# A change to a kernel

A Trainium2 kernel in Tile. Each change is traced through the code before it is run; then its result is given, and at the end why.

## The inputs

From the reference program:

~~~python
D_MODEL = 1024
BATCH = 1
SEQ = 256
DEPTH = 1
CHUNK = 64
Q_BLOCK = 128
MEM_LEN = 256
EPS = 1e-6
DA_HEADS = 4
DA_QK_DIM = D_MODEL // 16
DA_V_DIM = 2 * DA_QK_DIM
DA_QK_COLS = DA_HEADS * 2 * DA_QK_DIM
DA_WIDTH = DA_HEADS * DA_V_DIM
GLA_HEADS = 4
GLA_K_DIM = D_MODEL // 16
GLA_V_DIM = D_MODEL // 8
GLA_QK_COLS = GLA_HEADS * GLA_K_DIM
GLA_WIDTH = GLA_HEADS * GLA_V_DIM
GLA_GATE_RANK = 16
GLA_TAU = 16.0
MIX_WIDTH = DA_WIDTH + GLA_WIDTH
IN_WIDTH = 2 * DA_QK_COLS + DA_WIDTH + 2 * GLA_QK_COLS + 2 * GLA_WIDTH + GLA_GATE_RANK
CROSS_HEADS = 4
CROSS_DIM = D_MODEL // CROSS_HEADS
N_GROUPS = 4
EXPERTS_PER_GROUP = 8
N_EXPERTS = N_GROUPS * EXPERTS_PER_GROUP
TOP_K = 2
D_EXPERT = D_MODEL // 2
EXPERT_BLOCK = 128
HEAD_DIM = 64
MOBA_HEADS = 8
MOBA_BLOCK = 256
MOBA_TOPK = 3
MOBA_Q_CHUNK = 8
DSA_HEADS = 8
DSA_TOPK = 256
DSA_Q_CHUNK = 16
IDX_HEADS = 8
IDX_DIM = 64
X_HEADS = 4
X_HEAD_DIM = 128
ROPE_THETA = 10000.0
RMS_EPS = 1e-6
N_BRANCH = 3
NEG_INF = -jnp.inf
def setup_inputs(seed=0):
    out = dict(first_inputs(seed))
    for name, value in second_inputs(seed + 1).items():
        if name != "x":
            out[name + "_2"] = value
    return out
def setup_inputs(seed=0):
    import zlib
    import numpy as np
    out = dict(_drawn_inputs(seed))
    spreads = {}
    factors = {'da_q_norm': 3.73,
     'lambda_k2': 5.096,
     'da_out_norm': 2.812,
     'gla_gate_b': 3.104,
     'gla_out_norm': 3.799,
     'norm_cross': 8.0,
     'norm_mem': 8.0,
     'cross_q_norm': 8.0,
     'cross_k_norm': 6.621,
     'b_group': 8.0,
     'b_expert': 4.527,
     'g_in_2': 7.54,
     'b_merge_2': 8.0,
     'g_mem_2': 8.0,
     'g_final_2': 2.67}
    for name, (base, spread) in spreads.items():
        noise = np.random.default_rng([zlib.crc32(name.encode()), seed]).standard_normal(out[name].shape)
        drawn = base * np.exp(spread * noise) if base else spread * noise
        out[name] = __import__('jax').numpy.asarray(drawn.astype(out[name].dtype))
    for name, factor in factors.items():
        out[name] = (out[name] * factor).astype(out[name].dtype)
    return out
~~~

## The kernel

This version passes the check below. Parts that the changes do not touch are left out, as marked.

~~~python
from contextlib import ExitStack, nullcontext
import numpy as np
import concourse.bass as bass
import concourse.tile as tile
from concourse import mybir
from concourse._compat import with_exitstack
F32 = mybir.dt.float32
F32R = mybir.dt.float32r
BF = mybir.dt.bfloat16
I32 = mybir.dt.int32
U8 = mybir.dt.uint8
OP = mybir.AluOpType
AF = mybir.ActivationFunctionType
AX = mybir.AxisListType
P = 128
T = 256
D = 1024
PSUM = bass.MemoryType.PSUM
NEG = -1e30
LAM_INIT = 0.8 - 0.6
PRIO = 400
V_MIX, V_CROSS, V_MEM, V_FFN, V_IN2, V_MEM2, V_MERGE = 0, 8, 16, 24, 32, 40, 48
V_DAQ, V_DAK, V_DAO, V_GLAO, V_CQ, V_CK = 72, 73, 74, 75, 76, 78
NVEC = 80
C_ID, C_U, C_IOTA, C_ROW, C_ONE, C_COS, C_SIN, C_CAUS = 0, 128, 256, 320, 321, 449, 577, 705
NCST = 961
M_TRI, M_BLK, M_MSK, M_PAIR = 0, 384, 640, 896
NMX = 898
def shape_constants():
# ... lines 30 to 32 left out
    same = (i[:, None] // 64) == (i[None, :] // 64)
    L = (same & (i[:, None] <= i[None, :])).astype(np.float32)
# ... lines 35 to 58 left out
def tile_layers(ctx: ExitStack, tc: tile.TileContext, A, out, dbg=None, upto=99):
    nc = tc.nc
    V, S, PE, G, SP = nc.vector, nc.scalar, nc.tensor, nc.gpsimd, nc.sync
    R1, R2, R3, UT, K2A, K2B = 5, 6, 1, 8, 26, 31
    REUSE = dict(reuse_waits="tile")
    const = ctx.enter_context(tc.tile_pool(name="const", bufs=1))
    small = ctx.enter_context(tc.tile_pool(name="small", bufs=4))
    ring1 = ctx.enter_context(tc.tile_pool(name="ring1", bufs=1))
    utp = ctx.enter_context(tc.tile_pool(name="utp", bufs=1))
    wspf = ctx.enter_context(tc.tile_pool(name="wspf", bufs=1))
    pmm = ctx.enter_context(tc.tile_pool(name="pmm", bufs=4, space=PSUM))
    psm = ctx.enter_context(tc.tile_pool(name="psm", bufs=4, space=PSUM))
    st = {"ring2": None, "n": 0, "floor": 10 ** 9}
    ORDER = "222222uuuu11111uuu3u"
    def unit(dt=F32):
        if st["ring2"] is None:
            return ring1.tile([P, 2048], dt, tag="w1", name="w1", bufs=R1)
        r = ORDER[st["n"] % len(ORDER)]
        st["n"] += 1
        if r == "u":
            return ut((P, 2048), dt)
        if r == "1":
            return ring1.tile([P, 2048], dt, tag="w1", name="w1", bufs=R1)
        if r == "2":
            return st["ring2"].tile([P, 2048], dt, tag="w2", name="w2", bufs=R2)
        return st["ring3"].tile([P, 2048], dt, tag="w3", name="w3", bufs=R3)
    def mmp(shape=(P, 512)):
        return pmm.tile(list(shape), F32, tag="mm", name="mm")
    def smp(shape=(P, 512)):
        return psm.tile(list(shape), F32, tag="sm", name="sm")
    def tiny(n, dt=F32):
        return small.tile([P, n], dt, tag=f"t{n}", name=f"t{n}", bufs=8 if n < 32 else 3)
    def k2(shape=(P, 512), dt=F32):
        return st["k2"].tile(list(shape), dt, tag="k2", name="k2")
    def ut(shape=(P, 2048), dt=F32, name="ut"):
        return utp.tile(list(shape), dt, tag="ut", name=name, bufs=UT)
    def dump(name, ap):
        if dbg is not None and name in dbg:
            SP.dma_start(dbg[name], ap)
    def open_layer(n, k2n, wn):
        st["wsp"] = tc.alloc_tile_pool(name="wsp" + n, bufs=wn, **REUSE)
        st["k2"] = tc.alloc_tile_pool(name="k2" + n, bufs=k2n, **REUSE)
    def close_layer():
        for k in ("k2", "wsp"):
            st[k].release()
    def w_units(W, c0, n, k0, nd, dmas=1):
        us = []
        for k in range(k0, k0 + nd, 4):
            u = unit()
            v = u[:, :4 * n].rearrange("p (d n) -> p d n", d=4)
            c = 4 // dmas
            for i in range(0, 4, c):
                SP.dma_start(v[:, i:i + c], W[(k + i) * P:(k + i + c) * P, c0:c0 + n].rearrange("(d p) n -> p d n", p=P))
            us.append(v)
        return us
    h = const.tile([P, 2, D], F32, name="h")
    cst = const.tile([P, NCST], F32, name="cst")
# ... lines 116 to 120 left out
        for tt in range(2):
            SP.dma_start(h[:, tt, b * 512:(b + 1) * 512], A["x"][tt * P:(tt + 1) * P, b * 512:(b + 1) * 512])
        us += w_units(A["w_in"], 0, 512, 4 * b, 4, 2)
    mx = tc.alloc_tile_pool(name="mx", bufs=1, **REUSE)
    vec_r = mx.tile([NVEC, P], F32, name="vec_r")
# ... lines 126 to 128 left out
    cstm = mx.tile([P, NMX], F32, name="cstm")
    wgr = mx.tile([P, 128], F32, name="wgr")
    gw = mx.tile([16, 256], F32, name="gw")
    gb = mx.tile([P, 256], F32, name="gb")
    wrt = mx.tile([P, 320], F32, name="wrt")
    brt = const.tile([P, 40], F32, name="brt")
    lamv = mx.tile([P, 4, 64], F32, name="lamv")
    ident = cst[:, C_ID:C_ID + P]
    tri = cstm[:, M_TRI:M_TRI + 384]
    ones = cst[:, C_ONE:C_ONE + P]
    iota = cst[:, C_IOTA:C_IOTA + 32]
    iota1 = cst[:, C_IOTA + 32:C_IOTA + 64]
    U = cst[:, C_U:C_U + P]
    vec = const.tile([P, NVEC], F32, name="vec")
# ... lines 143 to 145 left out
    hb = const.tile([P, 26], F32, name="hb")
# ... lines 147 to 149 left out
    junk_a = const.tile([P, 512], BF, name="junk_a")
    def col(i):
        return vec[:, i:i + 1]
# ... lines 153 to 170 left out
    def rsqrt2(x):
        y, q = tiny(2), tiny(2)
        V.tensor_scalar(y.bitcast(I32), x.bitcast(I32), -0.5, float(0x5f3759df), op0=OP.mult, op1=OP.add)
        for f in (3.0, 12.0, 768.0):
            for c in range(2):
                s = slice(c, c + 1)
                V.scalar_tensor_tensor(q[:, s], y[:, s], y[:, s], x[:, s], op0=OP.mult, op1=OP.mult)
            for c in range(2):
                s = slice(c, c + 1)
                V.scalar_tensor_tensor(y[:, s], q[:, s], f, y[:, s], op0=OP.subtract, op1=OP.mult)
        return y
    def row_ms(src):
        p = tiny(4)
        for b in range(2):
            S.activation(junk_a, src(0, b), AF.Square, scale=1 / 32, accum_out=p[:, 2 * b:2 * b + 1])
            V.scalar_tensor_tensor(junk_a, src(1, b), 1 / 1024, src(1, b), op0=OP.mult, op1=OP.mult,
                                   accum_out=p[:, 2 * b + 1:2 * b + 2])
        return p
    def row_stats(p):
        ss, ev = tiny(2), tiny(2)
        V.scalar_tensor_tensor(ss, p[:, 0:2], 1e-6, p[:, 2:4], op0=OP.add, op1=OP.add)
        G.tensor_scalar(ev, ss, 1e-6, None, op0=OP.mult)
        return rsqrt(ss, 1.0, 2, 0.0), ev
    def rows4(t=None):
        if t is not None:
            return lambda tt, b: t[:, tt, b * 512:(b + 1) * 512]
        ts = [[k2() for _ in range(2)] for _ in range(2)]
        return lambda tt, b: ts[tt][b]
    def load_rows(src):
        r = rows4()
        for tt in range(2):
            for b in range(2):
                SP.dma_start(r(tt, b), src[tt * P:(tt + 1) * P, b * 512:(b + 1) * 512])
        return r
    hss = {}
    def residual(ps, blk):
        for tt in range(2):
            hs = h[:, tt, blk * 512:(blk + 1) * 512]
            V.tensor_tensor(hs, ps[tt], hs, op=OP.add)
        if blk == 0:
            hss["p"] = tiny(4)
        for tt in range(2):
            S.activation(junk_a[:, :512], h[:, tt, blk * 512:(blk + 1) * 512], AF.Square, scale=1 / 32,
                         accum_out=hss["p"][:, 2 * blk + tt:2 * blk + tt + 1])
    def h_rs():
        ss = tiny(2)
        V.scalar_tensor_tensor(ss, hss["p"][:, 0:2], 1e-6, hss["p"][:, 2:4], op0=OP.add, op1=OP.add)
        return rsqrt2(ss)
    def scaled(xn, src, rs):
        for b in range(2):
            V.tensor_scalar(xn(0, b), src(0, b), rs[:, 0:1], None, op0=OP.mult)
            S.activation(xn(1, b), src(1, b), AF.Copy, scale=rs[:, 1:2])
        return xn
    def evac_split(hi, lo, ps, g=None):
        if g is None:
            S.activation(hi, ps, AF.Copy)
            V.tensor_tensor(lo, ps, hi.bitcast(F32), op=OP.subtract)
        else:
            st["ev"] = (S.activation(hi, ps, AF.Copy, scale=g),
                        V.scalar_tensor_tensor(lo, ps, g, hi.bitcast(F32), op0=OP.mult, op1=OP.subtract))
    def ut_pair():
        return ut((P, 8, T), F32R, "uh"), ut((P, 8, T), F32R, "ul")
    def feature_major(xn, v0, pair=None, qs=range(4)):
        uh, ul = pair or ut_pair()
        for q in qs:
            ps = smp((P, 2, T))
            for tt in range(2):
                for dd in range(2):
                    d = 2 * q + dd
                    PE.transpose(ps[:, dd, tt * P:(tt + 1) * P], xn(tt, d // 4)[:, d % 4 * P:(d % 4 + 1) * P], ident)
            for dd in range(2):
                d = 2 * q + dd
                evac_split(uh[:, d], ul[:, d], ps[:, dd], col(v0 + d))
        return uh, ul
    hsrc = rows4(h)
    def w_split(src, fill):
        d, n = src.shape[1:]
        if fill:
            wh = wspf.tile([P, d * n], F32R, tag="whf", name="whf", bufs=2)
            wl = wspf.tile([P, d * n], F32R, tag="wlf", name="wlf", bufs=2)
        else:
            wh = st["wsp"].tile([P, d * n], F32R, tag="whm", name="whm")
            wl = st["wsp"].tile([P, d * n], F32R, tag="wlm", name="wlm")
        wh = wh.rearrange("p (d n) -> p d n", d=d)
        wl = wl.rearrange("p (d n) -> p d n", d=d)
        with tc.high_priority(offset=0 if fill else max(0, min(PRIO, tc.cur_priority - st["floor"]))):
# ... lines 257 to 266 left out
        at = 0
# ... lines 268 to 290 left out
        def __init__(self, uT, W, c0, form):
            self.a, self.form, self.ps, self.k = (uT, W, c0), form, None, 0
            self.us = w_units(W, c0, 512, 0, 8)
        def run(self, n=8):
            n = min(n, 8 - self.k)
            self.ps = gemm(*self.a, 512, self.form, fill=1, ps=self.ps, part=(self.k, n), us=self.us)
            self.k += n
    def gemm_res(uT, W, then=None, halves=(0, 1)):
        ps = [None, None]
        for half in halves:
            for blk in range(2):
                ps[blk] = gemm(uT, W, blk * 512, 512, "A", ps=ps[blk], part=(4 * half, 4),
                               ends=(4 * halves[0], 4 * halves[1] + 3))
        for blk in range(2):
            residual(ps[blk], blk)
            if then:
                then(blk)
    W_IN = A["w_in"]
# ... lines 309 to 318 left out
    msk = mx.tile([P, 256], U8, name="msk")
# ... lines 320 to 326 left out
    grT = mx.tile([16, T], F32, name="grT")
    V.tensor_copy(grT, gps[:16, :T])
    zps = smp((P, 2, 256))
    for tt in range(2):
        PE.matmul(zps[:, tt], grT[:, tt * P:(tt + 1) * P], gw, start=True, stop=True)
    z, az = k2((P, 2, 256)), k2((P, 2, 256))
    for tt in range(2):
        V.scalar_tensor_tensor(z[:, tt], zps[:, tt], rs1[:, tt:tt + 1], gb, op0=OP.mult, op1=OP.add)
    V.scalar_tensor_tensor(az, z, -1.0, z, op0=OP.mult, op1=OP.max)
    S.activation(az, az, AF.Exp, scale=-1.0)
    S.activation(az, az, AF.Ln, bias=1.0)
    la = k2((P, 2, 256))
    V.scalar_tensor_tensor(la, z, 0.0, az, op0=OP.min, op1=OP.subtract)
# ... lines 340 to 344 left out
        V.tensor_scalar(dqT[f], dqps[f], col(V_DAQ), None, op0=OP.mult)
# ... lines 346 to 354 left out
    for tt in range(2):
# ... lines 356 to 361 left out
    V.tensor_scalar(sc_q, rq, 0.125, None, op0=OP.mult)
    V.tensor_scalar(ns_q, rq, -0.125, None, op0=OP.mult)
    Ex = ut((P, 4, 2, T), name="Ex")
    for tt in range(2):
# ... lines 366 to 375 left out
        for tt in range(2):
            V.tensor_tensor(kn_[tt], dkps[tt].rearrange("p (a b) -> p a b", a=8),
                            rk[:, 8 * tt:8 * tt + 8, None].to_broadcast([P, 8, 64]), op=OP.mult)
    Ub, ones_b = const.tile([P, P], BF, name="Ub"), const.tile([P, P], BF, name="ones_b")
# ... lines 380 to 385 left out
    def mem_T():
        mT.extend(feature_major(memx, V_MEM))
        mst.extend(row_stats(row_ms(memx)))
# ... lines 389 to 392 left out
    def mem_gemm(i, n=8):
        if i not in mf:
            mf[i] = Filler(mT, A["w_ckv"], i * 512, "A")
        mf[i].run(n)
    def mem_keys(blk):
        ps = mf[blk].ps
        ss4 = tiny(4)
        mkn[blk] = kn_ = [k2((P, 2, 256)) for _ in range(2)]
        for tt in range(2):
            S.activation(kn_[tt].rearrange("p a b -> p (a b)"), ps[tt], AF.Copy)
        for tt in range(2):
            for hh in range(2):
                S.activation(junk_a[:, :256], kn_[tt][:, hh], AF.Square, accum_out=ss4[:, 2 * tt + hh:2 * tt + hh + 1])
        rk = rsqrt(ss4, 1.0 / 256, 4, mst[1])
        for tt in range(2):
            G.tensor_tensor(kn_[tt], kn_[tt], rk[:, 2 * tt:2 * tt + 2, None].to_broadcast([P, 2, 256]), op=OP.mult)
    def mem_keys_T(blk):
        kn_ = mkn[blk]
        for hh in range(2):
            pt = smp((P, 2, T))
            for tt in range(2):
                for cc in range(2):
                    PE.transpose(pt[:, cc, tt * P:(tt + 1) * P], kn_[tt][:, hh, cc * P:(cc + 1) * P],
                                 ident)
            for cc in range(2):
                S.activation(kT[2 * blk + hh][:, cc], pt[:, cc], AF.Copy, scale=col(V_CK + cc))
    def mem_values(blk):
        ps = mf[2 + blk].ps
        if blk == 0:
            vvs.append(ut((P, 4, 512), name="vv"))
        for tt in range(2):
            S.activation(vvs[0][:, 2 * tt + blk], ps[tt], AF.Copy, scale=mst[0][:, tt:tt + 1])
    dkT = []
    for tt in range(2):
# ... lines 427 to 430 left out
        S.activation(x, ps, AF.Copy, scale=col(V_DAK))
        dkT.append(x)
    R1t = mx.tile([P, T], F32, name="R1t")
    ps = smp((P, 2, P))
    for tt in range(2):
# ... lines 436 to 439 left out
    lt = mx.tile([P, 64], F32, name="lt")
# ... lines 441 to 445 left out
    nlam = const.tile([P, 1], F32, name="nlam")
# ... lines 447 to 485 left out
    def diff_pT(tt):
        pT = []
        for kt in range(tt + 1):
            ps = smp((P, 4, P))
            for hd in range(4):
                PE.transpose(ps[:, hd], smt[tt][hd][0][:, kt * P:(kt + 1) * P], ident)
            p = k2((P, 4, P))
            S.activation(p, ps, AF.Copy)
            pT.append(p)
        pTd.append(pT)
# ... lines 496 to 500 left out
    V.scalar_tensor_tensor(gq, qps[0], 0.125, Rb, op0=OP.mult, op1=OP.mult)
    V.tensor_tensor(gk, qps[1], Rb, op=OP.mult)
    for o, x, e in ((qp, gq, e_pos), (qn, gq, e_neg), (qr, gq, e_run), (kn, gk, e_neg), (kp, gk, e_pos), (kd, gk, e_end)):
        V.tensor_tensor(o, x, e, op=OP.mult)
    gv = [k2() for _ in range(2)]
    vps2 = gemm(u1, W_IN, 2048, 512, "A")
    for tt in range(2):
        S.activation(gv[tt], vps2[tt], AF.Copy, scale=rs1[:, tt:tt + 1])
    diff_scores(1)
    aT = [k2((P, 4, P)) for _ in range(2)]
    for tt in range(2):
# ... lines 512 to 514 left out
        for hp in range(2):
            for w, (kk, qq) in enumerate(((kn, qp), (kp, qn))):
                for r in range(2):
                    rs_ = slice(64 * r, 64 * r + 64)
                    PE.matmul(pss[r][:, w, hp], kk[rs_, hp, tsl], qq[rs_, hp, tsl], start=True, stop=True)
        for r in range(2):
            for w in range(2):
                V.copy_predicated(aT[tt][:, r::2], msk[:, None, w * P:(w + 1) * P].to_broadcast([P, 2, P]), pss[r][:, w])
    kdT = k2((P, 2, 2, P))
    for tt in range(2):
        ps = smp((P, 2, P))
        for f in range(2):
            PE.transpose(ps[:, f], kd[:, f, tt * P:(tt + 1) * P], ident)
        S.activation(kdT[:, tt], ps, AF.Copy)
    mem_T()
    dv = [k2() for _ in range(2)]
    dps = gemm(u1, W_IN, 1024, 512, "A")
    for tt in range(2):
        S.activation(dv[tt], dps[tt], AF.Copy, scale=rs1[:, tt:tt + 1])
    diff_pT(0)
    state = [None]
    for c in range(3):
        rs_ = slice(64 * (c % 2), 64 * (c % 2) + 64)
        ps = smp((P, 2, P))
        for hp in range(2):
            for r in range(2):
                PE.matmul(ps[64 * r:64 * r + 64, hp], kdT[rs_, c // 2, hp, 64 * r:64 * r + 64],
                          gv[c // 2][rs_, (2 * hp + r) * P:(2 * hp + r + 1) * P], start=True, stop=True)
        s = k2((P, 2, P))
        if c == 0:
# ... lines 545 to 554 left out
    for tt in range(2):
        o = k2((P, 4, P))
        pss = [smp((P, 2, P)) for _ in range(2)]
        for hp in range(2):
            for r in range(2):
                hd = 2 * hp + r
                PE.matmul(pss[r][:, hp], aT[tt][:, hd], gv[tt][:, hd * P:(hd + 1) * P], start=True, stop=True)
            for cc in range(2):
                c = 2 * tt + cc
                for r in range(2) if c else ():
                    rs_ = slice(64 * r, 64 * r + 64)
                    PE.matmul(pss[r][64 * cc:64 * cc + 64, hp], qr[rs_, hp, c * 64:c * 64 + 64], state[c][rs_, hp],
                              start=False, stop=True, skip_group_check=True)
        for r in range(2):
            V.tensor_copy(o[:, r::2], pss[r])
# ... lines 570 to 583 left out
    for tt in range(2):
# ... lines 585 to 588 left out
        for hd in range(4):
            S.activation(junk_a[:, :P], ps[:, hd], AF.Square, scale=r8s[tt][:, hd, 0:1],
                         accum_out=ss4[:, 4 * tt + hd:4 * tt + hd + 1])
        dps4.append(ps)
    gt = []
    for tt in range(2):
        t = k2()
        S.activation(t, gps2[tt], AF.Tanh, scale=hr1[:, tt:tt + 1])
        V.scalar_tensor_tensor(t, t, 1.0, gps2[tt], op0=OP.add, op1=OP.mult)
        gt.append(t)
    for tt in range(2):
# ... lines 600 to 606 left out
    for tt in range(2):
# ... lines 608 to 615 left out
    def cat(b, src, g, tt):
        ps = smp((P, 4, P))
        for hd in range(4):
            PE.transpose(ps[:, hd], src[:, hd], ident)
        sl = (slice(None), slice(4 * b, 4 * b + 4), slice(tt * P, (tt + 1) * P))
        evac_split(ch[sl], cl[sl], ps, g)
    ch, cl = ut_pair()
    for tt in range(2):
        cat(1, og[tt], hb[:, 25:26], tt)
    for tt in range(2):
        cat(0, da[tt], hb[:, 24:25], tt)
    uc = []
    def uc_half(b):
        uc[:] = feature_major(hsrc, V_CROSS, uc or None, range(2 * b, 2 * b + 2))
    gemm_res((ch, cl), A["w_o"], uc_half, (1, 0))
    dump("h1", h)
# ... lines 632 to 651 left out
    for hd in range(4):
        for tt in range(2):
            PE.matmul(rq_ps[:, tt, hd:hd + 1], sq[hd][:, tt * P:(tt + 1) * P], ones[:, :1], start=True, stop=True)
    rq = rsqrt(rq_ps.rearrange("p a b -> p (a b)"), 1.0 / 256, 8, evc)
    sc_q, ns_q = tiny(8), tiny(8)
# ... lines 657 to 662 left out
    for hp in range(2):
        for tt in range(2):
# ... lines 665 to 673 left out
            for hh in range(2):
                j = 2 * hp + hh
                S.activation(e[:, hh], ps[:, hh], AF.Exp, bias=nb[:, hh:hh + 1],
                             scale=sc_q[:, 4 * tt + j:4 * tt + j + 1], accum_out=s2[:, hh:hh + 1])
            V.reciprocal(r2, s2)
            for hh in range(2):
# ... lines 680 to 684 left out
    for hd in range(4):
        ps = smp((P, 2, T))
        for tt in range(2):
            for mt in range(2):
                PE.transpose(ps[:, mt, tt * P:(tt + 1) * P], pt_in[hd][tt][:, mt * P:(mt + 1) * P], ident)
        p = wspf.tile([P, 2, T], F32, tag="whf", name="p", bufs=2)
        S.activation(p, ps, AF.Copy)
        ps = smp((P, 2, T))
        for dc in range(2):
# ... lines 694 to 699 left out
    lps = []
    def by_chunk(t):
        v = t.rearrange("p t (b f k) -> p t b k f", b=2, k=4)
        return lambda tt, d: v[:, tt, d // 4, d % 4]
    def rows_T(xfT, x, b):
        for q in range(2 * b, 2 * b + 2):
            ps = smp((P, 2, T))
            for tt in range(2):
                for dd in range(2):
                    d = 2 * q + dd
                    PE.transpose(ps[:, dd, tt * P:(tt + 1) * P], x(tt, d), ident)
            S.activation(xfT[:, 2 * q], ps[:, 0], AF.Copy, scale=col(V_FFN + 2 * q))
            V.tensor_scalar(xfT[:, 2 * q + 1], ps[:, 1], col(V_FFN + 2 * q + 1), None, op0=OP.mult)
    def logits(b):
        rows_T(xfT, by_chunk(h), b)
        if b == 0:
            lps.append(smp((P, 2, 40)))
        for d in range(4 * b, 4 * b + 4):
            for tt in range(2):
                PE.matmul(lps[0][:, tt], xfT[:, d, tt * P:(tt + 1) * P], wrt[:, d * 40:(d + 1) * 40], start=d + tt == 0,
                          stop=d == 7, skip_group_check=True)
    gemm_res((oh, ol), A["w_co"], logits)
    dump("h2", h)
    close_layer()
    mx.release()
    if upto <= 2:
        return
    moeb = tc.alloc_tile_pool(name="moeb", bufs=1, **REUSE)
    st["ring3"] = tc.alloc_tile_pool(name="ring3", bufs=1, **REUSE)
    st["ring2"] = tc.alloc_tile_pool(name="ring2", bufs=1, **REUSE)
    def mt(shape, name, dt=F32):
        return moeb.tile([P] + list(shape), dt, name=name)
    def bc(ap, n):
        return ap[:, :, None].to_broadcast([P, 2, n])
    xnt = mt([2, D], "xn")
    rs = row_stats(hss["p"])[0]
    for b in range(2):
        for tt in range(2):
            S.activation(rows4(xnt)(tt, b), hsrc(tt, b), AF.Copy, scale=rs[:, tt:tt + 1])
    xn = by_chunk(xnt)
    lg = mt([2, 40], "lg")
    for tt in range(2):
        V.scalar_tensor_tensor(lg[:, tt], lps[0][:, tt], rs[:, tt:tt + 1], brt, op0=OP.mult, op1=OP.add)
    vals, vale = mt([2, 8], "vals"), mt([2, 8], "vale")
    G.memset(vals, 3e38)
    G.memset(vale, 3e38)
    pen, mle, ml2 = mt([2, 8], "pen"), mt([2, 32], "mle"), mt([2, 32], "ml2")
    V.tensor_reduce(vals[:, :, 0:1], lg[:, :, :4], axis=AX.X, op=OP.max)
    for tt in range(2):
        V.match_replace(pen[:, tt], vals[:, tt], lg[:, tt, :8], 1e37)
    V.tensor_scalar(pen, pen, 1e36, NEG, op0=OP.is_lt, op1=OP.mult)
    V.tensor_tensor(mle.rearrange("p a (g e) -> p a g e", g=4), lg[:, :, 8:].rearrange("p a (g e) -> p a g e", g=4),
                    pen[:, :, :4, None].to_broadcast([P, 2, 4, 8]), op=OP.add)
    top = mt([2, 8], "top")
    for tt in range(2):
        V.max(top[:, tt], mle[:, tt])
    V.tensor_copy(vale[:, :, :2], top[:, :, :2])
    for tt in range(2):
        V.match_replace(ml2[:, tt], vale[:, tt], mle[:, tt], 1e37)
    M = mt([2, 32], "M", BF)
    V.tensor_scalar(M, ml2, 1e36, None, op0=OP.is_gt)
    pps = smp((P, 2, 32))
    PE.matmul(pps[:, 0], Ub, M[:, 0], start=True, stop=True)
    PE.matmul(pps[:, 1], ones_b, M[:, 0], start=True, stop=False)
    PE.matmul(pps[:, 1], Ub, M[:, 1], start=False, stop=True)
    pos, over = mt([2, 32], "pos"), mt([2, 32], "over")
    V.scalar_tensor_tensor(pos, pps, 1.0, M, op0=OP.add, op1=OP.mult)
    sel = {}
    def gather(q, half):
        if half == 0:
            Dm = moeb.tile([P, 2, 4, 32], F32, tag="Dm", name="Dm", bufs=2)
            for tt in range(2):
                V.tensor_tensor(Dm[:, tt], iota1[:, None, :].to_broadcast([P, 4, 32]),
                                pos[:, tt, 4 * q:4 * q + 4, None].to_broadcast([P, 4, 32]), op=OP.is_equal)
            sel[q] = (Dm, moeb.tile([P, 8, P], F32, tag="xg", name="xg", bufs=2))
        Dm, xg = sel[q]
        ps = smp((P, 4, P))
        for dd in range(4):
            for tt in range(2):
                PE.matmul(ps[:, dd], xn(tt, 4 * half + dd), Dm[:, tt].rearrange("p e s -> p (e s)"),
                          start=tt == 0, stop=tt == 1)
        for dd in range(4):
            d = 4 * half + dd
            if dd % 2:
                S.activation(xg[:, d], ps[:, dd], AF.Copy, scale=col(V_FFN + d))
            else:
                V.tensor_scalar(xg[:, d], ps[:, dd], col(V_FFN + d), None, op0=OP.mult)
    gather(0, 0)
    eg, se, pg = mt([2, 4], "eg"), mt([2], "se"), mt([2], "pg")
    V.tensor_tensor(eg, lg[:, :, :4], vals[:, :, 0:1].to_broadcast([P, 2, 4]), op=OP.subtract)
    S.activation(eg, eg, AF.Exp)
    V.tensor_reduce(se, eg, axis=AX.X, op=OP.add)
    gate, den = mt([2, 32], "gate"), mt([2], "den")
    V.tensor_tensor(gate, mle, vale[:, :, 0:1].to_broadcast([P, 2, 32]), op=OP.subtract)
    S.activation(gate, gate, AF.Exp)
    V.tensor_tensor(gate, gate, M, op=OP.mult)
    V.tensor_reduce(den, gate, axis=AX.X, op=OP.add)
    V.tensor_tensor(den, den, se, op=OP.mult)
    V.reciprocal(pg, den)
    V.tensor_tensor(gate, gate, bc(pg, 32), op=OP.mult)
    V.tensor_scalar(over, pos, 32.5, None, op0=OP.is_gt)
    V.tensor_tensor(over, over, gate, op=OP.mult)
    cps = smp((P, 64))
    for tt in range(2):
        PE.matmul(cps[:32, 0:1], M[:, tt], ones_b[:, :1], start=tt == 0, stop=tt == 1)
    flag = moeb.tile([32, 1], F32, name="flag")
    V.tensor_scalar(flag, cps[:32, 0:1], 32.5, None, op0=OP.is_gt)
    cps = smp((P, 64))
    PE.matmul(cps[:32, 0:1], U[:32, :32], flag, start=True, stop=True)
    ohr = moeb.tile([32, 32], F32, name="ohr")
    V.tensor_scalar(ohr, iota[:32], cps[:32, 0:1], flag, op0=OP.is_equal, op1=OP.mult)
    cps = smp((P, 64))
    PE.matmul(cps[:1, :32], cst[:32, C_ROW:C_ROW + 1], ohr, start=True, stop=True)
    PE.matmul(cps[:1, 32:33], flag, ones[:32, :1], start=True, stop=True)
    lst = moeb.tile([1, 33], I32, name="lst")
    V.tensor_copy(lst, cps[:1, :33])
    loads, loaded = [], []
    def chained():
        return tc.issue_after(st["dma"].ins) if 0 < len(loaded) < len(ORDER) else nullcontext()
    def add_gu(q, k):
        def go(g, j):
            u = unit().rearrange("p (d n) -> p d n", d=4)
            with chained():
                st["dma"] = SP.dma_start(u, A[g][4 * q + j, 4 * k * P:(4 * k + 4) * P, :].rearrange("(p d) n -> p d n", p=P))
            return [u]
        loads.extend([lambda g=g, j=j: go(g, j) for g in ("w_e_gate", "w_e_up") for j in range(4)])
    def add_dn(q, k, fine):
        W = A["w_e_down"]
        def go(j):
            u = unit().rearrange("p (c n) -> p c n", c=2)
            with chained():
                st["dma"] = SP.dma_start(u, W[4 * q + j, 2 * k * P:2 * (k + 1) * P, :].rearrange("(p c) n -> p c n", p=P))
            return [u]
        def go_fine():
            us = [unit().rearrange("p (c n) -> p c n", c=2) for _ in range(4)]
            for cc in range(2):
                for b in range(2):
                    for j in range(4):
                        SP.dma_start(us[j][:, cc, b * 512:(b + 1) * 512],
                                     W[4 * q + j, 2 * k * P:2 * (k + 1) * P, b * 512:(b + 1) * 512]
                                     .rearrange("(p c) n -> p c n", p=P)[:, cc])
            return us
        loads.extend([go_fine] if fine else [lambda j=j: go(j) for j in range(4)])
    for q in range(8):
        for k in range(2):
            add_gu(q, k)
        for k in range(2):
            add_dn(q, k, fine=q == 7 and k == 1)
    def fetch(n):
        while len(loaded) < n:
            loaded.extend(loads.pop(0)())
    def weights(n):
        st["i"] += n
        fetch(st["i"])
        return loaded[st["i"] - n:st["i"]]
    st["i"] = 0
    fetch(len(ORDER))
    def silu_mul(o, gp, up, t):
        S.activation(t, gp, AF.Tanh, scale=0.5)
        V.scalar_tensor_tensor(t, t, 1.0, gp, op0=OP.add, op1=OP.mult)
        V.scalar_tensor_tensor(o, t, 0.5, up, op0=OP.mult, op1=OP.mult)
    def experts(q):
        Dm, xg = sel[q]
        gp, up = mmp(), mmp()
        for k in range(2):
            for g, ps in enumerate((gp, up)):
                us = weights(4)
                for dd in range(4):
                    d = 4 * k + dd
                    for j in range(4):
                        PE.matmul(ps[32 * j:32 * j + 32], xg[:, d, 32 * j:32 * j + 32], us[j][:, dd],
                                  start=d == 0, stop=d == 7, tile_position=(0, 32 * j))
                if q == 0 and k == g == 0:
                    gather(0, 1)
            if q < 7:
                gather(q + 1, k)
        t = wspf.tile([P, 512], F32, tag="whf", name="mt", bufs=2)
        silu_mul(t, gp, up, t)
        t4 = t.rearrange("p (k f c) -> p k c f", k=2, c=2)
        ps = smp((P, 4, P))
        for c in range(4):
            PE.transpose(ps[:, c], t4[:, c // 2, c % 2], ident)
        hT = moeb.tile([P, 4, P], F32, tag="hT", name="hT", bufs=1)
        S.activation(hT, ps, AF.Copy)
        V.tensor_tensor(Dm, Dm, gate[:, :, 4 * q:4 * q + 4, None].to_broadcast([P, 2, 4, 32]), op=OP.mult)
        ps = smp((P, 2, P))
        for tt in range(2):
            PE.transpose(ps[:, tt], Dm[:, tt].rearrange("p e s -> p (e s)"), ident)
        DT = moeb.tile([P, 2, P], F32, tag="DT", name="DT", bufs=1)
        V.tensor_copy(DT, ps)
        dn = [mmp(), mmp()]
        for k in range(2):
            us = weights(4)
            for cc in range(2):
                c = 2 * k + cc
                for b in range(2):
                    for j in range(4):
                        PE.matmul(dn[b][32 * j:32 * j + 32], hT[:, c, 32 * j:32 * j + 32],
                                  us[j][:, cc, b * 512:(b + 1) * 512], start=c == 0, stop=c == 3, tile_position=(0, 32 * j))
        o = [wspf.tile([P, 512], F32, tag="wlf", name="eo", bufs=2) for _ in range(2)]
        S.activation(o[0], dn[0], AF.Copy)
        S.activation(o[1][:, :256], dn[1][:, :256], AF.Copy)
        V.tensor_copy(o[1][:, 256:], dn[1][:, 256:])
        for b in range(2):
            ps = []
            for tt in range(2):
                ps.append(smp())
                PE.matmul(ps[tt], DT[:, tt], o[b], start=True, stop=True)
            if q == 7:
                residual(ps, b)
                u2r[:] = feature_major(hsrc, V_IN2, u2r or None, range(2 * b, 2 * b + 2))
            else:
                for tt in range(2):
                    hs = h[:, tt, b * 512:(b + 1) * 512]
                    V.tensor_tensor(hs, ps[tt], hs, op=OP.add)
    def overflow():
        xfT = ut((P, 8, T), name="xfo")
        ow = moeb.tile([P, 2, 512], F32, tag="xg", name="ow", bufs=2)
        hd_ = [wspf.tile([P, 2, T], F32, tag="wlf", name="eo", bufs=2) for _ in range(2)]
        for t in [xfT, ow] + hd_:
            G.memset(t[:, 0, :1], 0.0)
        n_over = nc.values_load(lst[0:1, 32:33], min_val=0, max_val=15)
        with tc.For_i(0, n_over, 1) as i:
            e = nc.values_load(lst[0:1, bass.ds(i, 1)], min_val=0, max_val=31)
            for b in range(2):
                rows_T(xfT, xn, b)
            gc = mt([2], "gc")
            V.tensor_copy(gc, over[:, :, bass.ds(e, 1)].rearrange("p a b -> p (a b)"))
            pss = [[mmp((P, 2, T)) for _ in range(2)] for _ in range(2)]
            for g, W in enumerate((A["w_e_gate"], A["w_e_up"])):
                for k in range(4):
                    SP.dma_start(ow, W[bass.ds(e, 1), (k // 2) * 512:(k // 2) * 512 + 512, :]
                                 .rearrange("o (p d) n -> p (o d) n", p=P)[:, k % 2 * 2:k % 2 * 2 + 2])
                    for dd in range(2):
                        d = 2 * k + dd
                        for c in range(4):
                            PE.matmul(pss[g][c // 2][:, c % 2], ow[:, dd, c * P:(c + 1) * P], xfT[:, d],
                                      start=d == 0 and c % 2 == 0, stop=d == 7, skip_group_check=True)
            for f in range(2):
                silu_mul(hd_[f], pss[0][f], pss[1][f], hd_[f])
            dn = [[mmp() for _ in range(2)] for _ in range(2)]
            for c in range(4):
                SP.dma_start(ow, A["w_e_down"][bass.ds(e, 1), c * P:(c + 1) * P, :].rearrange("o p (b n) -> p (o b) n", b=2))
                for tt in range(2):
                    for b in range(2):
                        PE.matmul(dn[tt][b], hd_[c // 2][:, c % 2, tt * P:(tt + 1) * P], ow[:, b], start=c == 0, stop=c == 3)
            for tt in range(2):
                for b in range(2):
                    hs = h[:, tt, b * 512:(b + 1) * 512]
                    V.scalar_tensor_tensor(hs, dn[tt][b], gc[:, tt:tt + 1], hs, op0=OP.mult, op1=OP.add)
    m2 = {}
    def mem2_in():
        t = ut((P, 2, D))
        for tt in range(2):
            SP.dma_start(t[:, tt], A["mem_2"][tt * P:(tt + 1) * P])
        m2["x"] = rows4(t)
    def mem2_T():
        m2["T"] = feature_major(scaled(m2["x"], m2["x"], row_stats(row_ms(m2["x"]))[0]), V_MEM2)
    xkv = []
    def mem2_k():
        xkv.append(ut((P, 4, 512), name="xkv"))
        ps = gemm(m2["T"], A["w_mem_kv_2"], 0, 512, "B", fill=1)
        for f in range(2):
            S.activation(xkv[0][:, f], ps[f].rearrange("p a b -> p (a b)"), AF.Copy)
    def mem2_v():
        ps = gemm(m2["T"], A["w_mem_kv_2"], 512, 512, "A", fill=1)
        for tt in range(2):
            S.activation(xkv[0][:, 2 + tt], ps[tt], AF.Copy)
    u2r = []
    for q in range(8):
        experts(q)
        if 1 < q < 6:
            (mem2_in, mem2_T, mem2_k, mem2_v)[q - 2]()
        if q == 0:
            fetch(st["i"] + 12)
            overflow()
    dump("h3", h)
    xkT = [xkv[0][:, f].rearrange("p (a b) -> p a b", a=2) for f in range(2)]
    xv = [xkv[0][:, 2 + tt] for tt in range(2)]
    st["ring2"].release()
    st["ring3"].release()
    st["ring2"] = None
    moeb.release()
    if upto <= 3:
        return
    open_layer("b", K2B, 2)
    W2 = A["w_in_2"]
    rs2 = row_stats(hss["p"])[0]
    u2 = feature_major(scaled(rows4(), hsrc, rs2), V_IN2)
    trig = k2((P, 2, 2, 64))
    for tt in range(2):
        V.tensor_scalar(trig[:, 0, tt], cst[:, C_COS + 64 * tt:C_COS + 64 * tt + 64], rs2[:, tt:tt + 1], None, op0=OP.mult)
        V.tensor_scalar(trig[:, 1, tt], cst[:, C_SIN + 64 * tt:C_SIN + 64 * tt + 64], rs2[:, tt:tt + 1], None, op0=OP.mult)
    def rope(o, ps, tt, late=False):
        n = ps.shape[1]
        cos = trig[:, 0, tt] if late else cst[:, C_COS + 64 * tt:C_COS + 64 * tt + 64]
        sin = trig[:, 1, tt] if late else cst[:, C_SIN + 64 * tt:C_SIN + 64 * tt + 64]
        cos, sin = (t[:, None, :].to_broadcast([P, n, 64]) for t in (cos, sin))
        a, b = k2((P, n, 64)), k2((P, n, 64))
        V.tensor_tensor(a, ps, cos, op=OP.mult)
        V.tensor_tensor(b, ps, sin, op=OP.mult)
        V.tensor_tensor(o[:, :, :32], a[:, :, :32], b[:, :, 32:], op=OP.add)
        V.tensor_tensor(o[:, :, 32:], a[:, :, 32:], b[:, :, :32], op=OP.add)
    def heads(ps):
        return ps.rearrange("p (a b) -> p a b", b=64)
    def roped_T(c0):
        ps = gemm(u2, W2, c0, 512, "A")
        r = []
        for tt in range(2):
            o = k2((P, 8, 64))
            rope(o, heads(ps[tt]), tt)
            r.append(pairs_T(o))
        return r
    def pairs_T(o):
        pt = smp((P, 4, P))
        for p in range(4):
            PE.transpose(pt[:, p], o[:, 2 * p:2 * p + 2].rearrange("p a b -> p (a b)"), ident)
        x = k2((P, 4, P))
        S.activation(x, pt, AF.Copy)
        return x
    ps0 = gemm(u2r, W2, 4096, 320, "A")
# ... lines 1021 to 1023 left out
    for tt in range(2):
        o, ik2 = k2((P, 8, 64)), k2((P, 2, 64))
        rope(o[:, :5], heads(ps0[tt][:, :320]), tt, True)
        rope(o[:, 5:8], heads(ps1[tt][:, :192]), tt, True)
        rope(ik2[:, :1], heads(ps1[tt][:, 192:256]), tt, True)
        V.tensor_copy(ik2[:, 1], ik2[:, 0])
        w = tiny(8)
# ... lines 1031 to 1038 left out
    for tt in range(2):
        nk = (tt + 1) * P
        acc = accs[tt]
        for p0 in range(0, 4, 4 // (tt + 1)):
            n = 4 // (tt + 1)
            pss = [smp((P, n, nk)) for _ in range(2)]
            for p in range(n):
                for r in range(2):
                    rs_ = slice(64 * r, 64 * r + 64)
                    PE.matmul(pss[r][:, p], iqT[tt][rs_, p0 + p], ikT[rs_, :nk], start=True, stop=True)
            for r in range(2):
                rl = k2((P, n, nk))
                S.activation(rl, pss[r], AF.Relu)
                for p in range(n):
# ... lines 1053 to 1055 left out
                    else:
                        V.scalar_tensor_tensor(acc, rl[:, p], wq[tt][:, g:g + 1], acc, op0=OP.mult, op1=OP.add)
        V.tensor_tensor(acc, acc, cst[:, C_CAUS + 256 - nk:C_CAUS + 256], op=OP.add)
    def top64(tt, n):
        for _ in range(n):
            t8 = tiny(8)
            V.max(t8, accs[tt])
            V.match_replace(accs[tt], t8, accs[tt], -3e38)
    def top_mask(tt):
        nk = (tt + 1) * P
        V.tensor_scalar(dmask[tt], accs[tt], -2e38, NEG, op0=OP.is_ge, op1=OP.mult)
        V.tensor_tensor(dmask[tt], dmask[tt], cst[:, C_CAUS + 256 - nk:C_CAUS + 256], op=OP.min)
    def gate_T(c0):
        ps = gemm(u2, W2, c0, 512, "B")
        r = []
        for f in range(2):
            t = k2((P, 2, T))
            S.activation(t, ps[f], AF.Tanh, scale=0.5)
            V.scalar_tensor_tensor(t, t, 1.0, ps[f], op0=OP.add, op1=OP.mult)
            r.append(t)
        return r
    def split4(ps2, sg):
        yh = [k2((P, 2, T), F32R) for _ in range(2)]
        yl = [k2((P, 2, T), F32R) for _ in range(2)]
        for f in range(2):
            y = k2((P, 2, T))
            V.scalar_tensor_tensor(y, ps2[f], 0.5, sg[f], op0=OP.mult, op1=OP.mult)
            S.activation(yh[f], y, AF.Copy)
            V.tensor_tensor(yl[f], y, yh[f].bitcast(F32), op=OP.subtract)
        return yh, yl
    class Chunks:
        def __init__(self, ts):
            self.ts = ts
        def __getitem__(self, ix):
            p, d = ix[0], ix[1]
            return self.ts[d // 2][(p, d % 2) + tuple(ix[2:])]
    def attend(qT, kT, v, masks):
        pT = [[None] * 2 for _ in range(2)]
        for tt in range(2):
# ... lines 1095 to 1098 left out
            for p0 in range(0, 4, n):
                pss = [smp((P, n, nk)) for _ in range(2)]
                for p in range(n):
                    for kt in range(tt + 1):
                        for r in range(2):
                            rs_ = slice(64 * r, 64 * r + 64)
                            PE.matmul(pss[r][:, p, kt * P:(kt + 1) * P], qT[tt][rs_, p0 + p], kT[kt][rs_, p0 + p],
                                      start=True, stop=True)
                for r in range(2):
                    x = k2((P, n, nk))
                    for p in range(n):
                        hd = 2 * (p0 + p) + r
                        V.tensor_tensor_reduce(x[:, p], pss[r][:, p], masks[tt], 1.0, -3e38, OP.add, OP.max, m8[:, hd:hd + 1])
                        V.tensor_scalar(nb[:, hd:hd + 1], m8[:, hd:hd + 1], -0.125, None, op0=OP.mult)
                        S.activation(x[:, p], x[:, p], AF.Exp, bias=nb[:, hd:hd + 1], scale=0.125,
                                     accum_out=s8[:, hd:hd + 1])
                        V.reciprocal(r8[:, hd:hd + 1], s8[:, hd:hd + 1])
                        V.tensor_scalar(x[:, p], x[:, p], r8[:, hd:hd + 1], None, op0=OP.mult)
                        e[hd] = x[:, p]
            for kt in range(tt + 1):
                pT[tt][kt] = []
                for hh in range(2):
# ... lines 1121 to 1123 left out
                    x = k2((P, 4, P))
                    S.activation(x, pt, AF.Copy)
                    pT[tt][kt].append(x)
        ys = []
# ... lines 1128 to 1139 left out
    def plain(c0):
        ps = gemm(u2, W2, c0, 512, "A")
        r = []
        for tt in range(2):
            x = k2()
            S.activation(x, ps[tt], AF.Copy)
            r.append(x)
        return r
    uacc = ut((P, 8, T), name="uacc")
    def branch(i, y, W, blk, first):
        gp = gemm(u2, W2, 5704 + i * D + blk * 512, 512, "B")
        tg = []
        for f in range(2):
            t = k2((P, 2, T))
            for cc in range(2):
                S.activation(t[:, cc], gp[f][:, cc], AF.Tanh, scale=0.5,
                             bias=hb[:, 8 * i + 4 * blk + 2 * f + cc:8 * i + 4 * blk + 2 * f + cc + 1])
            tg.append(t)
# ... lines 1158 to 1171 left out
    top64(1, 2)
    caus = [cst[:, C_CAUS + 128:C_CAUS + 256], cst[:, C_CAUS:C_CAUS + 256]]
    ym = split4(attend(mqT, mkT, mv, caus), mg)
    dqT = roped_T(2048)
# ... lines 1176 to 1178 left out
    for tt in range(2):
# ... lines 1180 to 1185 left out
    for f in range(2):
        S.activation(xqT[f], ps[f], AF.Copy)
    xgt = gate_T(5192)
    e = [[None] * 2 for _ in range(4)]
    isc = float(128.0 ** -0.5)
    for tt in range(2):
        m4, s4, nb, r4 = tiny(4), tiny(4), tiny(4), tiny(4)
        for f in range(2):
            ps = smp((P, 2, T))
            for hh in range(2):
                PE.matmul(ps[:, hh], xqT[f][:, hh, tt * P:(tt + 1) * P], xkT[f][:, hh], start=True, stop=True)
            c2 = slice(2 * f, 2 * f + 2)
            V.tensor_reduce(m4[:, c2], ps, axis=AX.X, op=OP.max)
            V.tensor_scalar(nb[:, c2], m4[:, c2], -isc, None, op0=OP.mult)
            x = k2((P, 2, T))
            for hh in range(2):
                j = 2 * f + hh
                S.activation(x[:, hh], ps[:, hh], AF.Exp, bias=nb[:, j:j + 1], scale=isc, accum_out=s4[:, j:j + 1])
            V.reciprocal(r4[:, c2], s4[:, c2])
            for hh in range(2):
# ... lines 1206 to 1209 left out
    for hd in range(4):
        ps = smp((P, 2, T))
        for tt in range(2):
            for m in range(2):
                PE.transpose(ps[:, m, tt * P:(tt + 1) * P], e[hd][tt][:, m * P:(m + 1) * P], ident)
        p = k2((P, 2, T))
        S.activation(p, ps, AF.Copy)
        if hd % 2 == 0:
            ys.append(smp((P, 2, T)))
# ... lines 1219 to 1235 left out
    S.dma_start(gfin, bass.AP(tensor=A["g_final"].tensor, offset=A["g_final"].offset, ap=[[0, P], [1, D]]))
    hg = [k2() for _ in range(2)]
    for tt in range(2):
        V.tensor_tensor(hg[tt], h[:, tt, :512], gfin[:, :512], op=OP.mult)
    rs = h_rs()
    V.tensor_scalar(rs, rs, -1.0 / 8192, None, op0=OP.mult)
    for tt in range(2):
        S.activation(hg[tt], hg[tt], AF.Copy, scale=rs[:, tt:tt + 1])
# ... lines 1244 to 1272 left out
_INS = ("x", "mem", "mem_2", "vecs", "cst", "cstm", "lam", "gw", "gb", "w_gr", "w_rt", "b_rt", "g_final",
        "w_in", "w_o", "w_cq", "w_ckv", "w_co", "w_e_gate", "w_e_up", "w_e_down", "w_in_2", "w_mem_kv_2",
        "w_up_moba_2", "w_up_dsa_2", "w_up_cross_2", "w_out_2")
def kernel(**inputs):
    import concourse.bacc as bacc
    from concourse.bass_utils import run_bass_kernel_spmd
    arrays = pack(inputs)
    nc = bacc.Bacc("TRN2", target_bir_lowering=False, num_devices=1)
    A = {k: nc.dram_tensor(k, arrays[k].shape, mybir.dt.from_np(arrays[k].dtype), kind="ExternalInput").ap()
         for k in _INS}
    out = nc.dram_tensor("out", (T, D), F32, kind="ExternalOutput").ap()
    with tile.TileContext(nc) as tc:
        tile_layers(tc, A, out)
    r = run_bass_kernel_spmd(nc, [{k: arrays[k] for k in _INS}], core_ids=[0])
    return r.results[0]["out"].reshape(1, T, D)
~~~

## The check

Each version is built for the chip and then run in the instruction-level simulator with its race detector on. The run must end, and the outputs must be finite and agree with the reference within bounds. A version can fail by a data race, a semaphore race, a deadlock, NaN or inf, wrong values, a read of memory that it has not written, or a refusal by the build. The simulator fills memory that was never written with NaN and refuses most reads of bytes that still belong to an earlier tile. Tile gives a tile its slot at its first write; tiles of one tag take their slots in the order in which the code first writes them, while other ready work may be reordered; a deadlock over slots is found when the kernel is built. The race detector takes semaphore waits and drains, with what follows from them, as order. Queue order serves between TensorE's matmuls and transposes, except in the row-tile case below; on another engine it does not order a compute instruction's write after an earlier compute instruction's read, whatever the distance. It also counts as data races, when nothing orders them, two engines on one PSUM bank and 32-partition quadrant, reads included; two matmuls from different row tiles of one tiling mode into one bank and quadrant; and two Pool instructions in which different Q7 cores both read or both write the same 16 partitions, the cores being counted from each operand's start partition. A wait on an engine's compute instruction covers its earlier compute instructions. Most reads of SBUF or PSUM bytes last written under another tensor's name are refused, padding included.

## Change 1, to the kernel above

~~~diff
--- before.py
+++ after.py
@@ -735,8 +735,10 @@
     rs = row_stats(hss["p"])[0]
     for b in range(2):
         for tt in range(2):
-            S.activation(rows4(xnt)(tt, b), hsrc(tt, b), AF.Copy, scale=rs[:, tt:tt + 1])
-    xn = by_chunk(xnt)
+            S.activation(xnt[:, tt, b * 512:(b + 1) * 512].rearrange("p (k f) -> p k f", k=4),
+                         hsrc(tt, b).rearrange("p (f k) -> p k f", k=4), AF.Copy, scale=rs[:, tt:tt + 1])
+    def xn(tt, d):
+        return xnt[:, tt, d * P:(d + 1) * P]
     lg = mt([2, 40], "lg")
     for tt in range(2):
         V.scalar_tensor_tensor(lg[:, tt], lps[0][:, tt], rs[:, tt:tt + 1], brt, op0=OP.mult, op1=OP.add)
@@ -799,20 +801,6 @@
     V.tensor_tensor(gate, gate, bc(pg, 32), op=OP.mult)
     V.tensor_scalar(over, pos, 32.5, None, op0=OP.is_gt)
     V.tensor_tensor(over, over, gate, op=OP.mult)
-    cps = smp((P, 64))
-    for tt in range(2):
-        PE.matmul(cps[:32, 0:1], M[:, tt], ones_b[:, :1], start=tt == 0, stop=tt == 1)
-    flag = moeb.tile([32, 1], F32, name="flag")
-    V.tensor_scalar(flag, cps[:32, 0:1], 32.5, None, op0=OP.is_gt)
-    cps = smp((P, 64))
-    PE.matmul(cps[:32, 0:1], U[:32, :32], flag, start=True, stop=True)
-    ohr = moeb.tile([32, 32], F32, name="ohr")
-    V.tensor_scalar(ohr, iota[:32], cps[:32, 0:1], flag, op0=OP.is_equal, op1=OP.mult)
-    cps = smp((P, 64))
-    PE.matmul(cps[:1, :32], cst[:32, C_ROW:C_ROW + 1], ohr, start=True, stop=True)
-    PE.matmul(cps[:1, 32:33], flag, ones[:32, :1], start=True, stop=True)
-    lst = moeb.tile([1, 33], I32, name="lst")
-    V.tensor_copy(lst, cps[:1, :33])
     loads, loaded = [], []
     def chained():
         return tc.issue_after(st["dma"].ins) if 0 < len(loaded) < len(ORDER) else nullcontext()
@@ -873,6 +861,8 @@
                     gather(0, 1)
             if q < 7:
                 gather(q + 1, k)
+            if q == k == 0:
+                sel["crowded"] = crowded()
         t = wspf.tile([P, 512], F32, tag="whf", name="mt", bufs=2)
         silu_mul(t, gp, up, t)
         t4 = t.rearrange("p (k f c) -> p k c f", k=2, c=2)
@@ -912,7 +902,23 @@
                 for tt in range(2):
                     hs = h[:, tt, b * 512:(b + 1) * 512]
                     V.tensor_tensor(hs, ps[tt], hs, op=OP.add)
-    def overflow():
+    def crowded():
+        cps = smp((P, 64))
+        for tt in range(2):
+            PE.matmul(cps[:32, 0:1], M[:, tt], ones_b[:, :1], start=tt == 0, stop=tt == 1)
+        flag = moeb.tile([32, 1], F32, name="flag")
+        V.tensor_scalar(flag, cps[:32, 0:1], 32.5, None, op0=OP.is_gt)
+        cps = smp((P, 64))
+        PE.matmul(cps[:32, 0:1], U[:32, :32], flag, start=True, stop=True)
+        ohr = moeb.tile([32, 32], F32, name="ohr")
+        V.tensor_scalar(ohr, iota[:32], cps[:32, 0:1], flag, op0=OP.is_equal, op1=OP.mult)
+        cps = smp((P, 64))
+        PE.matmul(cps[:1, :32], cst[:32, C_ROW:C_ROW + 1], ohr, start=True, stop=True)
+        PE.matmul(cps[:1, 32:33], flag, ones[:32, :1], start=True, stop=True)
+        lst = moeb.tile([1, 33], I32, name="lst")
+        V.tensor_copy(lst, cps[:1, :33])
+        return lst
+    def overflow(lst):
         xfT = ut((P, 8, T), name="xfo")
         ow = moeb.tile([P, 2, 512], F32, tag="xg", name="ow", bufs=2)
         hd_ = [wspf.tile([P, 2, T], F32, tag="wlf", name="eo", bufs=2) for _ in range(2)]
@@ -971,8 +977,8 @@
         if 1 < q < 6:
             (mem2_in, mem2_T, mem2_k, mem2_v)[q - 2]()
         if q == 0:
-            fetch(st["i"] + 12)
-            overflow()
+            fetch(st["i"] + 15)
+            overflow(sel["crowded"])
     dump("h3", h)
     xkT = [xkv[0][:, f].rearrange("p (a b) -> p a b", a=2) for f in range(2)]
     xv = [xkv[0][:, 2 + tt] for tt in range(2)]
~~~

### Trace

1. Hunks in order.
- Hunk 1: the four ScalarE writes of `xnt` (moeb, [P,2,1024] F32) now permute columns, and `xn` becomes a contiguous slice function.
- Hunk 2: the block making `flag`, `ohr`, `lst` and three `cps` tiles (psm, tag "sm", 4 slots) leaves its place after `over`.
- Hunk 3: `experts(0)` calls `crowded()` after `gather(1, 0)` and stores the result in `sel["crowded"]`.
- Hunk 4: `crowded` holds the moved block, and `overflow` takes `lst`.
- Hunk 5: the prefetch before the loop grows from `st["i"] + 12` to `st["i"] + 15`, touching tags w1, w2, w3 and ut.

2. Column mapping. The old `by_chunk(xnt)` took column b*512 + 4f + k for d = 4b + k. The new source view `"p (f k) -> p k f", k=4` gives h[b*512 + 4f + k] at (k, f), and the destination view `"p (k f) -> p k f"` puts it at b*512 + 128k + f. `xn(tt, d)` starts at d*128 = b*512 + 128k. Trips: d=0, f=1 reads xnt column 1, which holds h column 4. d=5, f=0 reads column 640, which holds h column 513. d=7, f=127 reads column 1023, which holds 512 + 508 + 3 = 1023. Each equals the old operand.

3. Are the operands legal? Both have partition dim 128 and free dims 4 by 128. The source steps are 1 and 4 elements, inside one row of `h`. The scale is still `rs[:, tt:tt + 1]`. The four writes cover (tt, b) in {0,1}², 512 columns each, so all 2048 columns are written under the name `xn` before `gather(0, 0)`. Source and destination are different tiles, so nothing overlaps in place.

4. Does a reader still expect the old layout? `gather` uses `xn(tt, 4 * half + dd)`, and `overflow` passes `xn` to `rows_T`, which calls `x(tt, d)`. Weights arrive as `"(p d) n -> p d n"` with d=4, so row 4p + d of a 512 block pairs with feature 4f + k. `logits` builds its own `by_chunk(h)`. No printed reader of `xnt` remains on the old form.

5. Names in `crowded`. It is defined after `experts` but before `for q in range(8): experts(q)`, so the closure resolves. It reads `M` (moeb), `ones_b` (const), and `U`, `iota`, `ones`, which are slices of const `cst`. None lives in the released `mx`. `sel` has integer keys elsewhere, so the string key collides with nothing. The test `q == k == 0` is true once, with k from the outer loop. `lst` is therefore written before `overflow(sel["crowded"])` reads `lst[0:1, 32:33]`.

6. Waits that went with the removed block: VectorE waited for each `cps` matmul group, TensorE for `flag` and `ohr`, and the register load for `lst`. Tile creates these from tile accesses, and every access moved with the block, so each dependency reappears at the new place.

7. PSUM. Can the moved matmuls disturb the open groups in `gp` and `up`? Those are pmm tiles. `cps` is a psm tile, padded to a bank, and two live tiles never share a bank. The start flag clears bits only in the output's own 2 KiB bank, as the Trainium skill's PSUM page states. Inside the last `cps`, the second `start=True` at column 32 clears bits but not the data of columns 0:32, and both groups are single matmuls. Their K is 32 from partition 0 in both, so one row tile. No new bank meeting arises.

8. Could the four "sm" slots lock? First writes in order are lps[0], two `rows_T` tiles of `logits(1)`, pps, gather(0,0), gather(0,1), gather(1,0), three `cps`, gather(1,1). `lps[0]` is released after `lg`, `pps` after `pos`, and each gather tile after its ScalarE and VectorE copies. `cps` number one waits for `flag`'s read only to be freed. Chain: matmul, VectorE `flag`, matmul, VectorE `ohr`, matmuls, VectorE `lst`. None of those VectorE ops needs a later matmul, so no cycle forms while TensorE waits on `flag`.

9. Prefetch count. Each q has 16 gate/up loads and 8 down loads, so `st["i"]` is 24 after q=0. The old target was 36 and the new one is 39, adding indices 36, 37 and 38. ORDER has length 20: positions 0-5 are "2", 6-9 "u", 10-14 "1", 15-17 "u", 18 "3", 19 "u". So 36 and 37 are "u", and 38 is "3".

10. Does any slot wait for a reader behind the loop? Ring 2 (6 slots): 20-25 take those of 0-5. Ring 1 (5 slots): 30-34 take those of 10-14. Ring 3 (1 slot): 38 takes that of 18. `experts(0)` reads 0-23, so all these predecessors are finished before the loop.

11. Tag "ut", 8 slots. Live before the loop: 26, 27, 28, 29, 35, 36, 37, which is 7, then `xfT` named "xfo" as the eighth. The predecessors are 6-9, 15-17 and 19, all read in q=0 (19 by the first down pass, 16-19). Is another "ut" tile alive? The cross-layer tiles were last read before the expert phase, `mem2_in` first runs at q=2, and `u2r` at q=7. The demand is exactly 8, so `G.memset(t[:, 0, :1], 0.0)` gets its slot before the loop.

12. After the loop, index 39 ("u") is fetched when `weights` reaches 40, in the last gate/up request of `experts(1)`. By then `xfT` is released, and 26 and 27 have been read by weights 24-27. It needs no later reader. Index 40 ("2") follows 20, read in q=0. By q=2, 48 loads are made, so the order is the old one again.

13. Other tags in `overflow`: `ow` takes `xg` of q=0 while `xg` of q=1 keeps the second slot. `hd_` takes the `eo` pair. Neither depends on the diff. Space is unchanged: `flag`, `ohr` and `lst` stay in moeb with the same shapes. `chained()` applies only for 0 < len(loaded) < 20, so the three extra DMAs gain no edge. Each has its own tile and is read under its own name in `experts(1)`.

14. The riskiest new access is the `xfT` memset with seven "ut" weight units already held before the loop. It is closed by `UT` = 8 and by `fetch(st["i"] + 15)` stopping at index 38, one short of the eighth "u". The next riskiest, the permuted `xnt` write, was closed by the index check of step 2. `gemm`, `rsqrt` and `w_split` are partly left out, but no changed line rests on them. The forecast is a pass.

Verdict before the run: it passes the check (chance of passing: 92 in 100).

### Result

The version passed the check. It also gave the right result on a Trainium2 chip.

## Why change 1 passed

A near version deadlocked:

~~~text
DeadlockException: Deadlock detected!
Tile Dm_3333 (needed by I-3334, InstTensorTensor from kernel.py::774) is waiting for a slot of tag 'Dm' (without tag= or offset=, a tile's tag is its name) of pool 'moeb' (bufs=2); all of that tag's slots are held by Dm_2731, Dm_3143.
Tile xfo_2921 (needed by I-2925, InstMemset from kernel.py::926) is waiting for a slot of tag 'ut' of pool 'utp' (bufs=8); all of that tag's slots are held by ut_2887, ut_2889, ut_2891, ut_2893, ut_2905, ut_2907, ut_2909, ut_2913.
[cut]
~~~

From that version to this one:

~~~diff
--- before.py
+++ after.py
@@ -978,5 +978,5 @@
             (mem2_in, mem2_T, mem2_k, mem2_v)[q - 2]()
         if q == 0:
-            fetch(st["i"] + len(ORDER) - 1)
+            fetch(st["i"] + 15)
             overflow(sel["crowded"])
     dump("h3", h)
~~~

The place most easily broken is tag `ut` (`UT` = 8) around the dynamic loop in `overflow`. The code sets the numbers: `ORDER` has 20 letters, eight of them "u", at positions 6-9, 15-17 and 19. After q=0, `st["i"]` is 24, so `fetch(st["i"] + 15)` stops at load 38. Loads 24 to 38 take seven `ut` slots (26-29, 35-37). The eighth is left for `xfT`, named "xfo", whose first write is `G.memset(t[:, 0, :1], 0.0)`. The seven loads are read only in `experts(1)`, which the code places after `overflow`.

The near version had `fetch(st["i"] + len(ORDER) - 1)`, which is 24 + 19 = 43, so it also made load 39, an eighth "u". Its message shows exactly that: `xfo_2921` waits for tag 'ut' with all eight slots held by `ut_2887` to `ut_2913`. Those names follow the letters: four tiles, a gap for five "1" loads, three tiles, a gap for the "3" load, then `ut_2913`. The holders are freed only by matmuls behind the loop, so no slot comes free. The wait of `Dm_3333` is likely a consequence of the same stall. The build found the cycle, so no program existed.

The permuted `xnt` write holds because `xn(tt, d)` reads the same h columns as before.

The trace in hindsight. Steps 9 to 11 decided it: seven "u" loads plus "xfo" make exactly 8, and load 39, the one that locked the near version, is fetched only in `experts(1)`, as step 12 says. Step 11's "The cross-layer tiles were last read before the expert phase" rests partly on left-out lines; the successful build settles that no such tile holds a needed slot. The check and the chip run also settle the doubts about the permuted `xnt` layout and the moved `cps` matmuls.

To carry over. When a prefetch ahead of a block that allocates from the same tag is deepened, count the tiles of that tag whose readers stand behind the block, add the block's own tiles, and compare the sum with `bufs`.
